# Transformer-style block: two gated FFNs, state-space and convolution branches, norms

A Trainium2 kernel in raw Bass, and a series of changes to it. Each change is traced through the code, then its result is given.

The kernel keeps the activations transposed in `XT` and runs a gated FFN, a mixing stage with a state-space branch and a depthwise convolution, a GLU, a pointwise and an output projection, a second FFN and a final norm. SP loads weights into the single raw buffers `Wraw` and `Draw`; ACT copies out a high part, DVE subtracts to get the low part, and PE sums three products of the parts in PSUM. GpSimd builds the state-space tables once, saves them to `d_tab`, and SP brings one block per mix trip back into `TAB`. Many columns of `TAB` are reused later, as norm scratch (`SQ`, `RS`, `NV`, `NT`) and as load buffers (`GAB`, `GBB`). Engines are ordered only by counting semaphores: `gu_full` and `gu_free` hand the `PU` banks between PE and their readers round by round, and `d_lo`, `w_lo`, `u_sb`, `ca_ld` and others guard the remaining buffers.

## The inputs

The reference program's inputs, by name, type and shape:

~~~text
x: float32 [1, 1024, 1024]
norm_ffn1_g: float32 [1, 1024]
w_ffn1_up: float32 [1, 1024, 5632]
w_ffn1_down: float32 [1, 2816, 1024]
norm_mix_g: float32 [1, 1024]
w_in: float32 [1, 1024, 5120]
ssm_a_re: float32 [1, 64, 64]
ssm_a_im: float32 [1, 64, 64]
ssm_log_dt: float32 [1, 64]
ssm_b_re: float32 [1, 64, 64, 16]
ssm_b_im: float32 [1, 64, 64, 16]
ssm_c_re: float32 [1, 64, 16, 64]
ssm_c_im: float32 [1, 64, 16, 64]
ssm_d: float32 [1, 1024]
w_ssm_glu: float32 [1, 1024, 2048]
conv_dw_w: float32 [1, 31, 1, 1024]
conv_dw_b: float32 [1, 1024]
conv_ln_g: float32 [1, 1024]
conv_ln_b: float32 [1, 1024]
w_conv_pw: float32 [1, 1024, 1024]
w_out: float32 [1, 1024, 1024]
norm_ffn2_g: float32 [1, 1024]
w_ffn2_up: float32 [1, 1024, 5632]
w_ffn2_down: float32 [1, 2816, 1024]
norm_final_g: float32 [1024]
~~~

## The kernel

This version passes the check below. Parts that the changes do not touch are left out, as marked.

~~~python
from contextlib import ExitStack
import math
import numpy as np
import concourse.bass as bass
from concourse import mybir
from concourse.alu_op_type import AluOpType as ALU
F32 = mybir.dt.float32
F32R = mybir.dt.float32r
I32 = mybir.dt.int32
ACT = mybir.ActivationFunctionType
P = 128
D = 1024
L = 1024
KT = D // P
DFF = ((8 * D // 3 + 127) // 128) * 128
FT = DFF // P
FI = FT // 2
HW = 512
J = 8
C = L // J
SG = 16
NS = 64
NG = D // SG
GQ = P // SG
PR = GQ // 2
NP = NG // 2
TAPS = 31
PAD = 4
ZB = 2 * J - 1
RMS_EPS = 1e-6
LN_EPS = 1e-5
GELU_A = 0.044715
GELU_S = 2.0 * math.sqrt(2.0 / math.pi)
RINT = 12582912.0
RSQRT_SEED = 1597463007.0
T_BAR, T_BAI = 0, PR * J * SG
T_CAR = 2 * PR * J * SG
T_CAI = T_CAR + PR * (J + 1) * SG
T_COS = T_CAI + PR * (J + 1) * SG
T_SIN = T_COS + PR * C
T_M8 = T_SIN + PR * C
T_ALL = T_M8 + PR
def pieces(x, bits, n):
    out = []
    for _ in range(n - 1):
        e = math.floor(math.log2(abs(x)))
        s = 2.0 ** (bits - 1 - e)
        v = math.floor(abs(x) * s) / s * (1 if x > 0 else -1)
        out.append(v)
        x -= v
    out.append(float(np.float32(x)))
    return out
class Count:
    def __init__(self, sem):
        self.sem, self.n = sem, 0
    def up(self, ins, by=1):
        ins.then_inc(self.sem, by)
        self.n += by
        return self.n
def build(nc, x, norm_ffn1_g, w_ffn1_up, w_ffn1_down, norm_mix_g, w_in, ssm_a_re, ssm_a_im, ssm_log_dt,
# ... lines 61 to 63 left out
    def sb(name, shape, dt=F32):
        return ctx.enter_context(nc.sbuf_tensor(name, shape, dt))
    def sem(name):
        return ctx.enter_context(nc.semaphore(name))
    def sems(name, n):
        return [sem(f"{name}{i}") for i in range(n)]
    def scratch(name, shape):
        return nc.dram_tensor(name, shape, F32).ap()
# ... lines 72 to 80 left out
    XT = sb("XT", [P, KT, L])
# ... lines 82 to 91 left out
    G = [sb(f"G{h}", [P, HW]) for h in range(2)]
    TAB = sb("TAB", [P, T_ALL])
    RT = sb("RT", [P, 2, PR, P])
    S = sb("S", [P, 2, PR, C + 1])
    TMP = sb("TMP", [P, 3, HW])
# ... lines 97 to 105 left out
    Z = xf[:, 0:ZB * (PAD + C)].rearrange("p (b c) -> p b c", b=ZB)
    o = ZB * (PAD + C)
    CV, UY, UGf, YC, MTf, KKf = [xf[:, o + i * L:o + (i + 1) * L] for i in range(6)]
    UG = UGf.rearrange("p (g c) -> p g c", g=GQ)
    MT = MTf.rearrange("p (g n) -> p g n", g=GQ)
    KK = KKf.rearrange("p (g n) -> p g n", g=GQ)
    nrm = TAB[:, 0:6 * HW].rearrange("p (a n) -> p a n", a=6)
    SQ, RS, NV, NT = [nrm[:, 0, :], nrm[:, 1, :]], [nrm[:, 2, :], nrm[:, 3, :]], nrm[:, 4, :], nrm[:, 5, :]
# ... lines 114 to 121 left out
    CT = sf[:, 0:2 * NP * SG].rearrange("p (a r i) -> p a r i", a=2, i=SG)
    Cnat = [rt, sf[:, 0:L]]
    PW = tf[:, 0:2 * NP * (J + 1)].rearrange("p (a t r) -> p a t r", a=2, t=J + 1)
    E0 = 2 * NP * (J + 1)
    EE = tf[:, E0:E0 + 14 * NP].rearrange("p (a e r) -> p a e r", a=2, e=7)
# ... lines 127 to 133 left out
    Q0 += 2 * PR * SG
    ctq = tf[:, Q0:Q0 + 2 * PR * SG].rearrange("p (a r i) -> p a r i", a=2, i=SG)
    assert Q0 + 2 * PR * SG <= 3 * HW
    frfi = sb("frfi", [P, 2, NP])
    Bsc = sb("Bsc", [P, PR * C // 2])
    dd = sb("dd", [SG, GQ, SG])
    BA = TAB[:, T_BAR:T_CAR].rearrange("p (a r n) -> p a r n", a=2, n=J * SG)
    CA = TAB[:, T_CAR:T_COS].rearrange("p (a r n) -> p a r n", a=2, n=(J + 1) * SG)
    COS, SIN = TAB[:, T_COS:T_SIN], TAB[:, T_SIN:T_M8]
    M8q = TAB[:, T_M8:T_ALL]
    GAB = TAB[:, 0:L]
    glb = [RT[:, :, :, :].rearrange("p a b c -> p (a b c)"), TMP[:, :, :].rearrange("p a n -> p (a n)")[:, 0:L]]
    GBB = [TAB[:, L:2 * L], TAB[:, 2 * L:3 * L]]
    MAB = glb
    wflat = Wraw[:, :, :, :].rearrange("p s k n -> p (s k n)")
    xs = fin = [wflat[:, 0:D], wflat[:, D:2 * D], Draw[:, :]]
    PU = [[ctx.enter_context(nc.psum_tensor(f"PU{h}{s}", [P, HW], F32)) for s in range(2)] for h in range(2)]
    PD = [ctx.enter_context(nc.psum_tensor(f"PD{b}", [P, HW], F32)) for b in range(4)]
    PUf = [PU[0][0], PU[0][1], PU[1][0], PU[1][1]]
    R_MIX = FT
    R_GLU = R_MIX + 2 * KT
    R_PW = R_GLU + KT
    R_OUT = R_PW + KT // 2
    R_FFN2 = R_OUT + KT // 2
    R_END = R_FFN2 + FT
    U_MIX, U_FFN2 = FT, FT + KT
    w_raw, w_hi, w_lo = sem("w_raw"), sem("w_hi"), sem("w_lo")
    d_raw, d_hi, d_lo = sem("d_raw"), sem("d_hi"), sem("d_lo")
    gu_full, gu_free = sems("gu_full", 2), sems("gu_free", 2)
    g_ready = sems("g_ready", 2)
    const = sem("const")
    passed = sem("passed")
    x_ld, x_full, x_evac = sems("x_ld", 3), sem("x_full"), sem("x_evac")
    row_ld, row_bc, row_tr, par_in, vec_in = sem("row_ld"), sem("row_bc"), sem("row_tr"), sem("par_in"), sem("vec_in")
    c_ld, c_tr, c_in, b_ld = sem("c_ld"), sem("c_tr"), sem("c_in"), sem("b_ld")
    dw_ld, dw_tr, dw_in = sem("dw_ld"), sem("dw_tr"), sem("dw_in")
    par_chain, par_done = sem("par_chain"), sem("par_done")
    tab_chain, tab_built, tab_saved = sem("tab_chain"), sem("tab_built"), sem("tab_saved")
    norms = {n: {k: sem(f"{n}_{k}") for k in ("sq", "used", "chain", "hn", "hi", "lo")}
             for n in ("nf1", "nmx", "nf2", "nfi")}
    ffns = {n: dict(ahi=sems(f"ahi{n}_", 2), alo=sems(f"alo{n}_", 2), full=sem(f"dfull{n}"),
                    free=sems(f"dfree{n}_", 4)) for n in (1, 2)}
    m = {k: sem("m_" + k) for k in (
        "x_saved ba_ld ca_ld rot_ld z z_rep conv cv_saved u_full0 u_full1 u_sb u_saved ug_ld rt_tr rt k_full k_sb k_d "
        "mt_ld delta rot chain y_full y_sb y_saved yc_ld gel gelu gelu_sig gelu_saved ga_w gb_w g_saved0 g_saved1 "
        "wq mt_zero s_zero gchain dd").split()}
    l = {k: sem("l_" + k) for k in (
        "ld sum_in mean cen chain sq var sig ln_sig aff").split()}
    b_ = {k: sem("b_" + k) for k in (
        "gl_ld gl_free gl_hi gl_lo ga_ld t t2 ma_saved p_hi p_lo gb_ld ma_ld m m2 m_hi m_lo xo_ld x xfin fin_tr fin_sb out_saved").split()}
    gl_ld, ma_saved, out_saved = sems("gl_ld", 2), sems("ma_saved", 2), sems("out_saved", 3)
    block = ctx.enter_context(nc.Block())
    cols = lambda w: w[0].rearrange("(k p) n -> p k n", p=P)
    x_rows = x[0].rearrange("(c j) d -> j c d", j=J)
    out_rows = out[0].rearrange("(c j) d -> j c d", j=J)
    hs = [slice(0, HW), slice(HW, L)]
    f32 = lambda ap: ap.bitcast(F32)
    def alone(eng):
        eng.sem_inc(passed, 1)
    @block.sync
    def _(sp):
        for j in range(J):
            if j >= 3:
                sp.wait_ge(x_full, 2 * (j - 2))
            sp.dma_start(xs[j % 3], x_rows[j]).then_inc(x_ld[j % 3], 16)
        def load_pair(src, col0, col1, raw_free):
            if raw_free is not None:
                sp.wait_ge(w_lo, raw_free)
            sp.dma_start(Wraw[:, 0], src[:, :, bass.ds(col0, P)]).then_inc(w_raw, 16)
            sp.dma_start(Wraw[:, 1], src[:, :, bass.ds(col1, P)]).then_inc(w_raw, 16)
        def load_unit(dst, src, raw_free):
            if raw_free is not None:
                sp.wait_ge(d_lo, raw_free)
                alone(sp)
            sp.dma_start(dst, src).then_inc(d_raw, 16)
        def ffn_loads(up, down, r0, u0, first):
            up, down = cols(up), down[0]
            if first:
                sp.wait_ge(x_full, 2 * J)
                load_pair(up, 0, DFF, None)
                load_unit(Draw[:, :], down[0:P, :], None)
                load_pair(up, P, DFF + P, 1)
                load_unit(Draw[:, :], down[P:2 * P, :], 1)
            with sp.Fori(1 if first else 0, FI) as i:
                for s in range(2):
                    load_pair(up, i * (2 * P) + s * P, i * (2 * P) + DFF + s * P, i * 2 + (r0 + s))
                    load_unit(Draw[:, :], down[bass.ds(i * (2 * P) + s * P, P), :], i * 2 + (u0 + s))
        ffn_loads(w_ffn1_up, w_ffn1_down, 0, 0, True)
        wi = cols(w_in)
        def mix_pair(q, s):
            r = q * 2 + (R_MIX + s)
            load_pair(wi, q * P + (1 + 2 * s) * D, q * P + (2 + 2 * s) * D, r)
        def mix_unit(q):
            load_unit(Draw[:, :].rearrange("p (k n) -> p k n", n=P), wi[:, :, bass.ds(q * P, P)], q + U_MIX)
        def glu_pair(p, r):
            load_pair(cols(w_ssm_glu), p * P, p * P + D, r)
# ... lines 230 to 234 left out
        for h in range(2):
            sp.dma_start(d_x[:, :, hs[h]].rearrange("k p n -> p k n"), XT[:, :, hs[h]]).then_inc(m["x_saved"], 16)
        sp.wait_ge(tab_saved, 16 * KT)
        sp.wait_ge(norms["nmx"]["lo"], 2 * KT)
        sp.dma_start(TAB[:, 0:T_CAR], d_tab[0, :, 0:T_CAR]).then_inc(m["ba_ld"], 16)
        def y_roundtrip(q):
            sp.wait_ge(m["y_sb"], q * 2 + 2)
            dst = d_y.rearrange("(g o) (t c) -> t o g c", g=GQ, t=J)
            for t in range(J):
                sp.dma_start(dst[t], UY[t * SG:(t + 1) * SG, :].rearrange("p (g c) -> p g c", g=GQ))\
                  .then_inc(m["y_saved"], 16)
            sp.wait_ge(m["y_saved"], q * (16 * J) + 16 * J)
            alone(sp)
            sp.wait_ge(m["gelu_saved"], q * 16)
            alone(sp)
            sp.dma_start(YC, d_y).then_inc(m["yc_ld"], 16)
        def gelu_store(q):
            sp.wait_ge(m["gelu"], q * 2 + 2)
            sp.dma_start(d_gelu[q] if isinstance(q, int) else d_gelu[bass.ds(q, 1)].rearrange("a p n -> (a p) n"), YC)\
              .then_inc(m["gelu_saved"], 16)
        def tile_of(t, q):
            return t[q] if isinstance(q, int) else t[bass.ds(q, 1)].rearrange("a p n -> (a p) n")
        def mix_loads(q, first, last):
            if last:
                glu_pair(0, R_GLU)
            else:
                mix_pair(q + 1, 0)
                mix_unit(q + 1)
            if not first:
                sp.wait_ge(m["rot"], q)
            sp.dma_start(TAB[:, T_COS:T_ALL], tile_of(d_tab, q)[:, T_COS:T_ALL]).then_inc(m["rot_ld"], 16)
            if last:
                glu_pair(1, R_GLU + 1)
            else:
                mix_pair(q + 1, 1)
            if not first:
                sp.wait_ge(m["y_full"], q)
            sp.dma_start(TAB[:, T_CAR:T_COS], tile_of(d_tab, q)[:, T_CAR:T_COS]).then_inc(m["ca_ld"], 16)
            if not first:
                y_roundtrip(q - 1)
            sp.wait_ge(m["u_sb"], q * 2 + 2)
            sp.dma_start(d_u, UY).then_inc(m["u_saved"], 16)
            sp.wait_ge(m["u_saved"], q * 16 + 16)
            src = d_u.rearrange("(g i) (j c) -> j i g c", g=GQ, j=J)
            for jr in range(J):
                sp.dma_start(UG[jr * SG:(jr + 1) * SG], src[J - 1 - jr]).then_inc(m["ug_ld"], 16)
            if not last:
                sp.wait_ge(m["k_full"], q + 1)
                sp.dma_start(TAB[:, 0:T_CAR], tile_of(d_tab, q + 1)[:, 0:T_CAR]).then_inc(m["ba_ld"], 16)
            sp.wait_ge(m["k_d"], q + 1)
            for jr in range(J):
# ... lines 286 to 290 left out
            for h in range(2):
                for n, dst in enumerate((d_ga, d_gb)):
                    if n == 0:
                        sp.wait_ge(m["ga_w"], q * 2 + (h + 1))
                    else:
                        sp.wait_ge(gu_free[h], q * 2 + (R_MIX + 2))
                    sp.dma_start(tile_of(dst, q)[:, hs[h]], G[n][:, :]).then_inc(m[f"g_saved{n}"], 16)
            sp.wait_ge(m["conv"], q * TAPS + TAPS)
# ... lines 299 to 309 left out
        def gelu_load(k):
            if k >= 2:
                sp.wait_ge(b_["gl_lo"], k - 1)
            sp.dma_start(glb[k % 2], d_gelu[k]).then_inc(gl_ld[k % 2], 16)
# ... lines 314 to 317 left out
        def glu_io(p):
            sp.wait_ge(b_["t"], p * 2)
            sp.dma_start(GAB, tile_of(d_ga, p)).then_inc(b_["ga_ld"], 16)
            for h in range(2):
                sp.wait_ge(b_["t"], p * 2 + (h + 1))
                sp.dma_start(tile_of(d_ma, p)[:, hs[h]], G[h][:, :]).then_inc(ma_saved[h], 16)
# ... lines 324 to 333 left out
        def pw_io(n):
            if n:
                sp.wait_ge(b_["m"], 4 * n)
            for a in range(2):
                sp.dma_start(GBB[a], d_gb[2 * n + a]).then_inc(b_["gb_ld"], 16)
                sp.dma_start(MAB[a], d_ma[2 * n + a]).then_inc(b_["gb_ld"], 16)
# ... lines 340 to 347 left out
        for n in range(KT // 2):
            if n == 0:
                sp.wait_ge(b_["m"], 4 * (KT // 2))
            else:
                sp.wait_ge(gu_free[1], R_OUT + n)
            for a in range(2):
                sp.dma_start(GBB[a], d_x[2 * n + a]).then_inc(b_["xo_ld"], 16)
            if n < 2:
                load_pair(wo, 2 * (n + 2) * P, (2 * (n + 2) + 1) * P, R_OUT + n + 2)
# ... lines 357 to 373 left out
    def _(pool):
        g = nc.gpsimd
        g.memset(ones[:, :], 1.0 / D).then_inc(const, 1)
        g.memset(ident[:, :], 0.0).then_inc(const, 1)
        pool.wait_ge(const, 2)
        g.affine_select(out=ident[:, :], in_=ident[:, :], compare_op=ALU.not_equal, fill=1.0, base=0,
                        pattern=[[-1, P]], channel_multiplier=1).then_inc(const, 1)
        n = 0
        def step(ins):
            nonlocal n
            ins.then_inc(tab_chain, 1)
            n += 1
            pool.wait_ge(tab_chain, n)
        def cmul(out_re, out_im, ar, ai, br, bi, t1, t2, do):
            do(g.tensor_tensor(t1, ar, br, ALU.mult))
            do(g.tensor_tensor(t2, ai, bi, ALU.mult))
            do(g.tensor_tensor(out_re, t1, t2, ALU.subtract))
            do(g.tensor_tensor(t1, ar, bi, ALU.mult))
            do(g.tensor_tensor(t2, ai, br, ALU.mult))
            do(g.tensor_tensor(out_im, t1, t2, ALU.add))
        pool.wait_ge(par_done, 1)
        pool.wait_ge(b_ld, 32)
        pool.wait_ge(c_in, 8)
        pool.wait_ge(norms["nf1"]["lo"], 2 * KT)
        fr = frfi[:, 0, :].unsqueeze(2).to_broadcast([P, NP, SG])
        fi = frfi[:, 1, :].unsqueeze(2).to_broadcast([P, NP, SG])
# ... lines 400 to 403 left out
        step(g.tensor_tensor(big[3], Bb[:, 0], fi, ALU.mult))
        step(g.tensor_tensor(Bb[:, 0], big[0], big[1], ALU.subtract))
        step(g.tensor_tensor(Bb[:, 1], big[2], big[3], ALU.add))
        base = n
        PER = 4 + 1 + 6 + 7 + 2 + 6 * 7
        with pool.Fori(0, KT) as q:
            n = 0
            def qstep(ins):
                nonlocal n
                ins.then_inc(tab_chain, 1)
                n += 1
                pool.wait_ge(tab_chain, q * PER + (base + n))
                if n in (17, 18, 19):
                    alone(pool)
            r4 = bass.ds(q * PR, PR)
            qstep(g.tensor_copy(pwq, PW[:, :, :, r4]))
            qstep(g.tensor_copy(eeq, EE[:, :, :, r4]))
            qstep(g.tensor_copy(bbq, Bb[:, :, r4, :]))
            qstep(g.tensor_copy(ctq, CT[:, :, r4, :]))
            pool.wait_ge(tab_saved, q * 16)
            qstep(g.tensor_copy(M8q, M8[:, r4]))
            pw_ = [[pwq[:, a, 0:nt, :].rearrange("p t r -> p r t").unsqueeze(3).to_broadcast([P, PR, nt, SG])
                    for a in range(2)] for nt in (J, J + 1)]
            def table(view, nt):
                return [view[:, a].rearrange("p r (t i) -> p r t i", i=SG) for a in range(2)]
            def wide(src, nt):
                return [src[:, a].unsqueeze(2).to_broadcast([P, PR, nt, SG]) for a in range(2)]
# ... lines 431 to 463 left out
            assert n == PER, n
            pool.dma_start(d_tab[bass.ds(q, 1)].rearrange("a p n -> (a p) n"), TAB[:, :]).then_inc(tab_saved, 16)
        pool.wait_ge(tab_saved, 16 * KT)
    @block.tensor
    def _(pe):
# ... lines 469 to 481 left out
        for n in range(4):
# ... lines 483 to 486 left out
            for t in range(4):
                last = tr(PD[(n + 1) % 4][:, t * P:(t + 1) * P], Cnat[n // 2][:, ((n % 2) * 4 + t) * P:((n % 2) * 4 + t + 1) * P],
                          ident[:, :])
            last.then_inc(c_tr, 1)
        for j in range(J):
            pe.wait_ge(x_ld[j % 3], 16 * (j // 3 + 1))
            for kh in range(2):
# ... lines 494 to 496 left out
                for k in range(4):
                    last = tr(PUf[n % 4][:, k * P:(k + 1) * P], xs[j % 3][:, (4 * kh + k) * P:(4 * kh + k + 1) * P],
                              ident[:, :])
                last.then_inc(x_full, 1)
        def norm_sums(name, r):
            nm = norms[name]
            if r:
                for h in range(2):
                    pe.wait_ge(gu_free[h], r)
            else:
                pe.wait_ge(x_evac, 2 * J)
            for n in range(2 * KT):
                pe.wait_ge(nm["sq"], n + 1)
                mm(PU[n // KT][0][:, :], ones[:, :], SQ[n % 2], start=n % KT == 0, stop=n % KT == KT - 1)\
                  .then_inc(nm["used"], 1)
        def pair_half(r, s, h, ready):
            if h == 0:
                pe.wait_ge(w_lo, r + 1)
            pe.wait_ge(gu_free[h], r)
            for k in range(KT):
                pe.wait_ge(*ready(k, h))
                for side in range(2):
                    o_ = PU[h][side][:, :]
                    mm(o_, Whi[s][:, side, k, :], Hhi[:, k, hs[h]], start=k == 0, stop=False)
                    mm(o_, Whi[s][:, side, k, :], Hlo[:, k, hs[h]], start=False, stop=False)
                    last = mm(o_, Wlo[s][:, side, k, :], Hhi[:, k, hs[h]], start=False, stop=k == KT - 1)
            last.then_inc(gu_full[h], 1)
        def ffn(n, r0, u0, ready):
            f = ffns[n]
            with pe.Fori(0, FI) as i:
                for s in range(2):
                    for h in range(2):
                        pair_half(i * 2 + (r0 + s), s, h, ready)
                pe.wait_ge(d_lo, i * 2 + (u0 + 2))
                for h in range(2):
                    pe.wait_ge(f["alo"][h], i * 2 + 2)
                    for d in range(KT):
                        b = (8 * h + d) % 4
                        pe.wait_ge(f["free"][b], i * 4 + (8 * h + d) // 4)
                        for s in range(2):
                            w = slice(d * P, (d + 1) * P)
                            mm(PD[b][:, :], Dhi[:, s, w], Ahi[:, s, hs[h]], start=s == 0, stop=False)
                            mm(PD[b][:, :], Dhi[:, s, w], Alo[:, s, hs[h]], start=False, stop=False)
                            last = mm(PD[b][:, :], Dlo[:, s, w], Ahi[:, s, hs[h]], start=False, stop=s == 1)
                        last.then_inc(f["full"], 1)
        norm_sums("nf1", 0)
        ffn(1, 0, 0, lambda k, h: (norms["nf1"]["lo"], KT * h + k + 1))
        norm_sums("nmx", R_MIX)
        mix_ready = lambda k, h: (norms["nmx"]["lo"], KT * h + k + 1)
        def s5_outputs(q):
            pe.wait_ge(m["mt_ld"], q * (16 * J) + 16 * J)
            pe.wait_ge(m["rot"], q + 1)
            for pr in range(PR):
                o_ = [PD[2 + g2][:, pr * P:(pr + 1) * P] for g2 in range(2)]
                half = [slice(NS * g2, NS * g2 + NS) for g2 in range(2)]
                for g2 in range(2):
                    mm(o_[g2], MT[:, 2 * pr + g2, :], UG[:, 2 * pr + g2, :], start=True, stop=False)
                for a in range(2):
                    for g2 in range(2):
                        last = mm(o_[g2], CA[half[g2], a, pr, SG:(J + 1) * SG], S[half[g2], a, pr, 0:C],
                                  start=False, stop=a == 1)
            last.then_inc(m["y_full"], 1)
        def mix(q, first):
            for h in range(2):
                pair_half(q * 2 + R_MIX, 0, h, mix_ready)
            if not first:
                s5_outputs(q - 1)
            pe.wait_ge(d_lo, q + (U_MIX + 1))
            if first:
                for b in range(4):
                    pe.wait_ge(ffns[1]["free"][b], 4 * FI)
            pe.wait_ge(m["k_sb"], q * 2)
            for h in range(2):
                for k in range(KT):
                    w = slice(k * P, (k + 1) * P)
                    mm(PD[h][:, :], Dhi[:, 0, w], Hhi[:, k, hs[h]], start=k == 0, stop=False)
                    mm(PD[h][:, :], Dhi[:, 0, w], Hlo[:, k, hs[h]], start=False, stop=False)
                    last = mm(PD[h][:, :], Dlo[:, 0, w], Hhi[:, k, hs[h]], start=False, stop=k == KT - 1)
                last.then_inc(m[f"u_full{h}"], 1)
            pe.wait_ge(m["ba_ld"], q * 16 + 16)
            pe.wait_ge(m["y_sb"], q * 2)
            for a in range(2):
                for pr in range(PR):
                    last = tr(PD[2 + a][:, pr * P:(pr + 1) * P], BA[:, a, pr, :], ident[:, :])
                last.then_inc(m["rt_tr"], 1)
            pe.wait_ge(m["ca_ld"], q * 16 + 16)
            pe.wait_ge(m["u_sb"], q * 2 + 2)
            alone(pe)
            for g2 in range(2):
                at = slice(NS * g2, NS * g2 + NS)
                for pr in range(PR):
                    for a in range(2):
                        last = mm(PD[g2][0:SG, pr * P:(pr + 1) * P], BA[at, a, pr, 0:SG], CA[at, a, pr, 0:J * SG],
                                  start=a == 0, stop=a == 1)
            last.then_inc(m["k_full"], 1)
            pair_half(q * 2 + (R_MIX + 1), 1, 0, mix_ready)
            pe.wait_ge(m["ug_ld"], q * (16 * J) + 16 * J)
            pe.wait_ge(m["rt"], q * 2 + 2)
            for g in range(GQ):
                at = slice(NS * (g % 2), NS * (g % 2) + NS)
                for a in range(2):
                    last = mm(PD[2 + a][at, (g // 2) * P:(g // 2 + 1) * P], RT[:, a, g // 2, at], UG[:, g, :],
                              start=True, stop=True)
            last.then_inc(m["delta"], 1)
            pair_half(q * 2 + (R_MIX + 1), 1, 1, mix_ready)
        mix(0, True)
# ... lines 603 to 605 left out
        def pairs(n, r0, lo):
            ready = lambda k, h: (lo, k + 1)
            with pe.Fori(0, n // 2) as i:
                for s in range(2):
                    for h in range(2):
                        pair_half(i * 2 + (r0 + s), s, h, ready)
        pairs(KT, R_GLU, b_["gl_lo"])
        pe.wait_ge(l["ld"], 16 * KT)
        pe.wait_ge(m["y_sb"], 2 * KT)
        for h in range(2):
            for k in range(KT):
                last = mm(PD[h][:, :], ones[:, :], XT[:, k, hs[h]], start=k == 0, stop=k == KT - 1)
            last.then_inc(l["mean"], 1)
        for n in range(2 * KT):
            pe.wait_ge(l["sq"], n + 1)
# ... lines 621 to 629 left out
        for j in range(J):
            pe.wait_ge(norms["nfi"]["hn"], KT * (j // 4 + 1))
            for kh in range(2):
# ... lines 633 to 635 left out
                for k in range(4):
                    last = tr(PD[n % 4][:, k * P:(k + 1) * P], XT[:, 4 * kh + k, j * P:(j + 1) * P], ident[:, :])
                last.then_inc(b_["fin_tr"], 1)
    @block.scalar
    def _(act):
# ... lines 641 to 657 left out
        fn(prow[:, 2, :].rearrange("r (a p) -> r a p", a=2), ldt[:, :].unsqueeze(2).to_broadcast([NP, 2, NS]),
           ACT.Copy).then_inc(row_bc, 1)
        act.wait_ge(row_tr, 5)
        act.wait_ge(dw_tr, KT)
        fn(par[:, :, :].rearrange("p a r -> p (a r)"), PD[0][:, 0:96], ACT.Copy).then_inc(par_in, 1)
        fn(vecs[:, :], PD[0][:, 96:96 + 7 * KT], ACT.Copy).then_inc(vec_in, 1)
        fn(dvec[:, :], PD[0][0:SG, 160:160 + NG], ACT.Copy).then_inc(vec_in, 1)
        fn(wdw[:, :, :].rearrange("p k t -> p (k t)"), PD[0][:, 256:256 + KT * TAPS], ACT.Copy).then_inc(dw_in, 1)
        act.wait_ge(c_tr, 4)
        for n in range(4):
            v = PD[(n + 1) % 4][:, :].rearrange("p (r a i) -> p a r i", a=2, i=SG)
            for g2 in range(2):
                at = slice(NS * g2, NS * g2 + NS)
                fn(CT[at, n // 2, (n % 2) * 16:(n % 2) * 16 + 16, :], v[at, g2], ACT.Copy).then_inc(c_in, 1)
        for a, b in enumerate((ssm_b_re, ssm_b_im)):
            act.dma_start(Bb[:, a], b[0].rearrange("(r a) p i -> (a p) r i", a=2)).then_inc(b_ld, 16)
        for n in range(2 * J):
            act.wait_ge(x_full, n + 1)
            fn(XT[:, 4 * (n % 2):4 * (n % 2) + 4, (n // 2) * P:(n // 2 + 1) * P],
               PUf[n % 4][:, :].rearrange("p (k c) -> p k c", c=P), ACT.Copy).then_inc(x_evac, 1)
        def split_pair(r, s, wait_used=True):
            act.wait_ge(w_raw, r * 32 + 32)
            if wait_used:
                act.wait_ge(gu_full[1], r - 1)
            fn(Whi[s][:, :, :, :], Wraw[:, :, :, :], ACT.Copy).then_inc(w_hi, 1)
        def split_unit(u, s, used, value):
            act.wait_ge(d_raw, u * 16 + 16)
            if used is not None:
                act.wait_ge(used, value)
            fn(Dhi[:, s, :], Draw[:, :], ACT.Copy).then_inc(d_hi, 1)
        def norm(name, xt_ready, split=True):
            nm = norms[name]
            for n in range(2 * KT):
                k, h = n % KT, n // KT
                act.wait_ge(*xt_ready(k, h))
                if n >= 2:
                    act.wait_ge(nm["used"], n - 1)
                fn(SQ[n % 2], XT[:, k, hs[h]], ACT.Square).then_inc(nm["sq"], 1)
            if split:
                for n in range(2 * KT):
                    act.wait_ge(nm["hn"], n + 1)
                    fn(Hhi[:, n % KT, hs[n // KT]], G[n % 2][:, :], ACT.Copy).then_inc(nm["hi"], 1)
        def ffn(n, r0, u0):
            f = ffns[n]
            act.wait_ge(norms["nf1" if n == 1 else "nf2"]["lo"], 2 * KT)
            def body(i, last):
                for s in range(2):
                    for h in range(2):
                        act.wait_ge(gu_full[h], i * 2 + (r0 + s + 1))
                        act.wait_ge(f["alo"][h], i * 2 + s)
                        fn(G[h][:, :], PU[h][0][:, :], ACT.Silu).then_inc(g_ready[h], 1)
                        if s == 0:
                            split_unit(i * 2 + (u0 + h), h, f["full"], i * 16)
                    if not last:
                        split_pair(i * 2 + (r0 + s + 2), s)
            with act.Fori(0, FI - 1) as i:
                body(i, False)
            body(FI - 1, r0 + FT == R_END)
# ... lines 716 to 721 left out
        def mix(q, first):
            r = q * 2 + R_MIX
            if first:
                act.wait_ge(norms["nmx"]["lo"], 2 * KT)
            for h in range(2):
                act.wait_ge(gu_full[h], r + 1)
                act.wait_ge(m[f"g_saved{h}"], q * 32)
                fn(G[h][:, :], PU[h][1][:, :], ACT.Sigmoid).then_inc(g_ready[h], 1)
                if h == 0:
                    if first:
                        split_unit(q + U_MIX, 0, ffns[1]["full"], 16 * FI)
                    else:
                        split_unit(q + U_MIX, 0, m["u_full1"], q)
            split_pair(r + 2, 0)
            if not first:
                act.wait_ge(m["y_full"], q)
                act.wait_ge(m["u_saved"], q * 16)
                evacuate_y()
            act.wait_ge(gu_free[0], r + 1)
            act.wait_ge(gu_free[1], r + 1)
            if first:
                act.wait_ge(m["mt_zero"], 2)
            fn(Z[:, 0:J - 1, PAD:PAD + C], Z[:, J:ZB, PAD - 1:PAD - 1 + C], ACT.Copy).then_inc(m["z_rep"], 1)
            for h in range(2):
                act.wait_ge(m[f"u_full{h}"], q + 1)
                act.wait_ge(m["y_saved"], q * (16 * J))
                if first:
                    act.wait_ge(m["x_saved"], 32)
                fn(UY[:, hs[h]], PD[h][:, :], ACT.Copy).then_inc(m["u_sb"], 1)
            for a in range(2):
                act.wait_ge(m["rt_tr"], q * 2 + (a + 1))
                fn(RT[:, a].rearrange("p r n -> p (r n)"), PD[2 + a][:, :], ACT.Copy).then_inc(m["rt"], 1)
            act.wait_ge(m["k_full"], q + 1)
            act.wait_ge(m["mt_ld"], q * (16 * J))
            for g2 in range(2):
                fn(KK[0:SG].rearrange("i (r a) n -> i a r n", a=2)[:, g2],
                   PD[g2][0:SG, :].rearrange("i (r n) -> i r n", n=P), ACT.Copy).then_inc(m["k_sb"], 1)
            if not first:
                gelu_sigmoid(q - 1)
            for h in range(2):
                act.wait_ge(gu_full[h], r + 2)
                for n in range(2):
                    if h == 0:
                        act.wait_ge(gu_free[n], r + 1)
                    else:
                        act.wait_ge(m[f"g_saved{n}"], q * 32 + 16)
                    fn(G[n][:, :], PU[h][n][:, :], ACT.Sigmoid).then_inc(m["ga_w"] if n == 0 else gu_free[h], 1)
            split_pair(r + 3, 1)
        def evacuate_y():
            for g2 in range(2):
                fn(UY.rearrange("p (r a c) -> p a r c", a=2, c=C)[:, g2], PD[2 + g2][:, :].rearrange("p (r c) -> p r c", c=C),
                   ACT.Copy).then_inc(m["y_sb"], 1)
        def gelu_sigmoid(q):
            for h in range(2):
                act.wait_ge(m["gel"], q * 2 + (h + 1))
                fn(TMP[:, h, :], TMP[:, h, :], ACT.Sigmoid, scale=GELU_S).then_inc(m["gelu_sig"], 1)
        mix(0, True)
        with act.Fori(1, KT) as q:
            mix(q, False)
        act.wait_ge(m["y_full"], KT)
        act.wait_ge(m["u_saved"], 16 * KT)
        evacuate_y()
        gelu_sigmoid(KT - 1)
        def split_h(src, ready, hi, used):
            act.wait_ge(gu_full[1], used)
            for k in range(KT):
                for w in ready(k):
                    act.wait_ge(*w)
                fn(Hhi[:, k, :], src(k), ACT.Copy).then_inc(hi, 1)
        split_h(lambda k: glb[k % 2], lambda k: [(gl_ld[k % 2], 16 * (k // 2 + 1))], b_["gl_hi"], R_GLU)
        for h in range(2):
            act.wait_ge(m[f"g_saved{h}"], 32 * KT)
        with act.Fori(0, KT // 2) as i:
            for s in range(2):
                for h in range(2):
                    act.wait_ge(gu_full[h], i * 2 + (R_GLU + s + 1))
                    act.wait_ge(ma_saved[h], i * 32 + s * 16)
                    fn(G[h][:, :], PU[h][1][:, :], ACT.Sigmoid).then_inc(g_ready[h], 1)
                split_pair(i * 2 + (R_GLU + s + 2), s)
        act.wait_ge(b_["t"], 2 * KT)
        for n in range(2 * KT):
            act.wait_ge(l["cen"], n + 1)
            if n >= 2:
                act.wait_ge(l["var"], n - 1)
            fn(SQ[n % 2], XT[:, n % KT, hs[n // KT]], ACT.Square).then_inc(l["sq"], 1)
        act.wait_ge(l["var"], 2 * KT)
        for n in range(2 * KT):
# ... lines 809 to 825 left out
        for n in range(2 * J):
            j = n // 2
            act.wait_ge(b_["fin_tr"], n + 1)
            if j >= 3:
                act.wait_ge(out_saved[j % 3], 16 * (j // 3))
            fn(fin[j % 3][:, (n % 2) * HW:(n % 2 + 1) * HW], PD[n % 4][:, :], ACT.Copy).then_inc(b_["fin_sb"], 1)
    @block.vector
    def _(dve):
# ... lines 834 to 836 left out
        def do(ins):
            nonlocal n_par
            ins.then_inc(par_chain, 1)
            n_par += 1
            dve.wait_ge(par_chain, n_par)
        def slot(i, e=8):
            return tmp12[:, i, 0:e, :]
# ... lines 844 to 941 left out
        def split_pair(r, s):
            dve.wait_ge(w_hi, r + 1)
            tt(Wlo[s][:, :, :, :], Wraw[:, :, :, :], f32(Whi[s][:, :, :, :]), ALU.subtract).then_inc(w_lo, 1)
        def split_unit(u, s):
            dve.wait_ge(d_hi, u + 1)
            tt(Dlo[:, s, :], Draw[:, :], f32(Dhi[:, s, :]), ALU.subtract).then_inc(d_lo, 1)
        def rsqrt(dst, src, eps, chain):
            def step(ins):
                dve.wait_ge(chain.sem, chain.up(ins))
            step(ts(NV, src, eps, None, ALU.add))
            step(ts(dst.bitcast(I32), NV.bitcast(I32), -0.5, RSQRT_SEED, ALU.mult, ALU.add))
            for _ in range(3):
                step(stt(NT, dst, -0.5, dst, ALU.mult, ALU.mult))
                step(tt(NT, NT, NV, ALU.mult))
                step(stt(dst, NT, 1.5, dst, ALU.add, ALU.mult))
        def norm(name, gain, split=True):
            nm = norms[name]
            chain = Count(nm["chain"])
            for h in range(2):
                dve.wait_ge(nm["used"], KT * (h + 1))
                rsqrt(RS[h], PU[h][0][:, :], RMS_EPS, chain)
                for k in range(KT + 1 if split else KT):
                    n = KT * h + k
                    if k < KT:
                        if split and n >= 2:
                            dve.wait_ge(nm["lo"], n - 1)
                        dst = G[n % 2][:, :] if split else XT[:, k, hs[h]]
                        stt(dst, XT[:, k, hs[h]], vecs[:, gain * KT + k:gain * KT + k + 1], RS[h], ALU.mult, ALU.mult)\
                            .then_inc(nm["hn"], 1)
                    if split and k >= 1:
                        dve.wait_ge(nm["hi"], n)
                        tt(Hlo[:, k - 1, hs[h]], G[(n - 1) % 2][:, :], f32(Hhi[:, k - 1, hs[h]]), ALU.subtract)\
                            .then_inc(nm["lo"], 1)
        def ffn(n, r0, u0, g0):
            f = ffns[n]
            def body(i, last):
                for s in range(2):
                    for h in range(2):
                        dve.wait_ge(g_ready[h], i * 2 + (g0 + s + 1))
                        tt(G[h][:, :], G[h][:, :], PU[h][1][:, :], ALU.mult).then_inc(gu_free[h], 1)
                        dve.wait_ge(gu_free[h], i * 2 + (r0 + s + 1))
                        dve.wait_ge(f["full"], i * 16)
                        v.tensor_copy(Ahi[:, s, hs[h]], G[h][:, :]).then_inc(f["ahi"][h], 1)
                        dve.wait_ge(f["ahi"][h], i * 2 + (s + 1))
                        tt(Alo[:, s, hs[h]], G[h][:, :], f32(Ahi[:, s, hs[h]]), ALU.subtract).then_inc(f["alo"][h], 1)
                        if s == 0:
                            split_unit(i * 2 + (u0 + h), h)
                    if not last:
                        split_pair(i * 2 + (r0 + s + 2), s)
                for h in range(2):
                    for d in range(KT):
                        z = 8 * h + d
                        dve.wait_ge(f["full"], i * 16 + (z + 1))
                        stt(XT[:, d, hs[h]], PD[z % 4][:, :], 0.5, XT[:, d, hs[h]], ALU.mult, ALU.add)\
                            .then_inc(f["free"][z % 4], 1)
            with dve.Fori(0, FI - 1) as i:
                body(i, False)
            body(FI - 1, r0 + FT == R_END)
# ... lines 1000 to 1010 left out
        ROT = 5 + 1 + 2 * PR + 6
        def taps(q, s0, s1):
            for s in range(s0, s1):
                z_ = Z[:, J - 1 - s % J:ZB - s % J, PAD - s // J:PAD - s // J + C]
                w_ = wq[:, TAPS - 1 - s:TAPS - s]
                if s == 0:
                    dve.wait_ge(m["z_rep"], q + 1)
                    dve.wait_ge(m["wq"], q * 3 + 3)
                    dve.wait_ge(m["cv_saved"], q * 16)
                    ts(CVb, z_, w_, wq[:, TAPS:TAPS + 1], ALU.mult, ALU.add).then_inc(m["conv"], 1)
                else:
                    dve.wait_ge(m["conv"], q * TAPS + s)
                    stt(CVb, z_, w_, CVb, ALU.mult, ALU.add).then_inc(m["conv"], 1)
        def gelu_in(q):
            dve.wait_ge(m["yc_ld"], q * 16 + 16)
            for h in range(2):
                t_ = TMP[:, h, :]
                tt(t_, YC[:, hs[h]], YC[:, hs[h]], ALU.mult).then_inc(m["gchain"], 1)
                dve.wait_ge(m["gchain"], q * 4 + (2 * h + 1))
                ts(t_, t_, GELU_A, 1.0, ALU.mult, ALU.add).then_inc(m["gchain"], 1)
                dve.wait_ge(m["gchain"], q * 4 + (2 * h + 2))
                tt(t_, t_, YC[:, hs[h]], ALU.mult).then_inc(m["gel"], 1)
        def gelu_out(q):
            for h in range(2):
                dve.wait_ge(m["gelu_sig"], q * 2 + (h + 1))
                tt(YC[:, hs[h]], YC[:, hs[h]], TMP[:, h, :], ALU.mult).then_inc(m["gelu"], 1)
# ... lines 1037 to 1063 left out
            def step(ins):
                nonlocal n
                ins.then_inc(m["chain"], 1)
                n += 1
                dve.wait_ge(m["chain"], q * ROT + n)
# ... lines 1069 to 1103 left out
        def split_h(src, hi, lo):
            for k in range(KT):
                dve.wait_ge(hi, k + 1)
                tt(Hlo[:, k, :], src(k), f32(Hhi[:, k, :]), ALU.subtract).then_inc(lo, 1)
        split_h(lambda k: glb[k % 2], b_["gl_hi"], b_["gl_lo"])
        with dve.Fori(0, KT // 2) as i:
            for s in range(2):
                for h in range(2):
                    dve.wait_ge(g_ready[h], i * 2 + (FT + KT + s + 1))
                    tt(G[h][:, :], G[h][:, :], PU[h][0][:, :], ALU.mult).then_inc(gu_free[h], 1)
                    dve.wait_ge(gu_free[h], i * 2 + (R_GLU + s + 1))
                    dve.wait_ge(b_["ga_ld"], i * 32 + (16 * s + 16))
                    tt(G[h][:, :], G[h][:, :], GAB[:, hs[h]], ALU.mult).then_inc(b_["t"], 1)
# ... lines 1117 to 1138 left out
        for n in range(KT // 2):
            dve.wait_ge(b_["gb_ld"], 64 * (n + 1))
            for h in range(2):
                dve.wait_ge(gu_full[h], R_PW + n + 1)
                for a in range(2):
                    tt(XT[:, 2 * n + a, hs[h]], GBB[a][:, hs[h]], PU[h][a][:, :], ALU.mult)\
                        .then_inc(b_["m2"] if a == 0 else gu_free[h], 1)
                dve.wait_ge(b_["m2"], 2 * n + h + 1)
                dve.wait_ge(gu_free[h], R_PW + n + 1)
                for a in range(2):
                    xt = XT[:, 2 * n + a, hs[h]]
                    tt(xt, xt, MAB[a][:, hs[h]], ALU.add).then_inc(b_["m"], 1)
            split_pair(R_PW + n + 2, n % 2)
        split_h(lambda k: XT[:, k, :], b_["m_hi"], b_["m_lo"])
        for n in range(KT // 2):
            dve.wait_ge(b_["xo_ld"], 32 * (n + 1))
            for h in range(2):
                dve.wait_ge(gu_full[h], R_OUT + n + 1)
                for a in range(2):
                    tt(XT[:, 2 * n + a, hs[h]], GBB[a][:, hs[h]], PU[h][a][:, :], ALU.add)\
                        .then_inc(b_["x"] if a == 0 else gu_free[h], 1)
            split_pair(R_OUT + n + 2, n % 2)
        for h in range(2):
            dve.wait_ge(gu_free[h], R_FFN2)
        norm("nf2", 2)
        ffn(2, R_FFN2, U_FFN2, FT + 2 * KT)
        norm("nfi", 3, False)
    ctx.close()
_INS = ["x", "norm_ffn1_g", "w_ffn1_up", "w_ffn1_down", "norm_mix_g", "w_in", "ssm_a_re", "ssm_a_im", "ssm_log_dt",
        "ssm_b_re", "ssm_b_im", "ssm_c_re", "ssm_c_im", "ssm_d", "w_ssm_glu", "conv_dw_w", "conv_dw_b", "conv_ln_g",
        "conv_ln_b", "w_conv_pw", "w_out", "norm_ffn2_g", "w_ffn2_up", "w_ffn2_down", "norm_final_g"]
def kernel(**inputs):
    import numpy as _np
    import concourse.bacc as _bacc
    from concourse import mybir as _mybir
    from concourse.bass_utils import run_bass_kernel_spmd as _run
    nc = _bacc.Bacc("TRN2", target_bir_lowering=False, num_devices=1)
    arrays, args = {}, []
    for name in _INS:
        a = _np.ascontiguousarray(inputs[name])
        arrays[f"in_{name}"] = a
        args.append(nc.dram_tensor(f"in_{name}", a.shape, _mybir.dt.from_np(a.dtype), kind="ExternalInput").ap())
    out = nc.dram_tensor("out", (1, L, D), F32, kind="ExternalOutput").ap()
# ... lines 1182 to 1185 left out
~~~

## The check

Each version is built for the chip and then run in the instruction-level simulator with its race detector on. The run must end, and the outputs must be finite and agree with the reference within bounds. A version can fail by a data race (a PSUM bank conflict among them), a semaphore race, a deadlock, NaN or inf, wrong values, a read of memory that it has not written, or a refusal by the build. The simulator fills memory that was never written with NaN and refuses most reads of bytes that still belong to an earlier tile.

## Change 1, to the kernel above

~~~diff
--- before.py
+++ after.py
@@ -1158,8 +1158,6 @@
                     tt(XT[:, 2 * n + a, hs[h]], GBB[a][:, hs[h]], PU[h][a][:, :], ALU.add)\
                         .then_inc(b_["x"] if a == 0 else gu_free[h], 1)
             split_pair(R_OUT + n + 2, n % 2)
-        for h in range(2):
-            dve.wait_ge(gu_free[h], R_FFN2)
         norm("nf2", 2)
         ffn(2, R_FFN2, U_FFN2, FT + 2 * KT)
         norm("nfi", 3, False)
~~~

The change removes the two `dve.wait_ge(gu_free[h], R_FFN2)` waits that stand on the vector engine before `norm("nf2", 2)`. Two things are to be checked: whether the wait on `nm["used"]` inside `norm` orders the engine's reads of `XT` after its own last writes there, and whether the writes of `XT` counted on `b_["x"]` rather than `gu_free` are ordered before those reads too.

For n = 3 the output loop writes `XT` tiles 6 and 7 with `tt(XT[:, 2 * n + a, hs[h]], ...)`. In `norm`, each `stt` that reads `XT` stands behind `dve.wait_ge(nm["used"], KT * (h + 1))`. The matmuls of `norm_sums` raise `used`, and for a non-zero round `pe.wait_ge(gu_free[h], r)` holds all of them, for both halves. Here r is 22 + 16 + 8 + 4 + 4 = 54: a lower round would let the `start=True` matmul overwrite `PU[0][0]` under the last adds, and increment 55 comes only in `ffn(2, R_FFN2, ...)`. So `used` at 8 already follows both 54th increments.

The a = 0 adds count on `b_["x"]`, the a = 1 adds on `gu_free[h]`. Per half, the a = 0 add is directly ahead of the a = 1 add on one in-order queue. The a = 1 add's completion is waited for, and that covers the a = 0 add ahead of it. Tile 6 is therefore ordered like tile 7.

Verdict: it passes the check.

Result: the version passed the check.

## Change 2, to the kernel above

This one passes the check and is taken as given; a later change starts from it.

~~~diff
--- before.py
+++ after.py
@@ -244,9 +244,7 @@
                 sp.dma_start(dst[t], UY[t * SG:(t + 1) * SG, :].rearrange("p (g c) -> p g c", g=GQ))\
                   .then_inc(m["y_saved"], 16)
             sp.wait_ge(m["y_saved"], q * (16 * J) + 16 * J)
-            alone(sp)
             sp.wait_ge(m["gelu_saved"], q * 16)
-            alone(sp)
             sp.dma_start(YC, d_y).then_inc(m["yc_ld"], 16)
         def gelu_store(q):
             sp.wait_ge(m["gelu"], q * 2 + 2)
@@ -413,8 +411,6 @@
                 ins.then_inc(tab_chain, 1)
                 n += 1
                 pool.wait_ge(tab_chain, q * PER + (base + n))
-                if n in (17, 18, 19):
-                    alone(pool)
             r4 = bass.ds(q * PR, PR)
             qstep(g.tensor_copy(pwq, PW[:, :, :, r4]))
             qstep(g.tensor_copy(eeq, EE[:, :, :, r4]))
~~~

## Change 3, on top of change 2

This one passes the check and is taken as given; later changes start from it.

~~~diff
--- before.py
+++ after.py
@@ -162,7 +162,6 @@
     gu_full, gu_free = sems("gu_full", 2), sems("gu_free", 2)
     g_ready = sems("g_ready", 2)
     const = sem("const")
-    passed = sem("passed")
     x_ld, x_full, x_evac = sems("x_ld", 3), sem("x_full"), sem("x_evac")
     row_ld, row_bc, row_tr, par_in, vec_in = sem("row_ld"), sem("row_bc"), sem("row_tr"), sem("par_in"), sem("vec_in")
     c_ld, c_tr, c_in, b_ld = sem("c_ld"), sem("c_tr"), sem("c_in"), sem("b_ld")
@@ -188,8 +187,6 @@
     out_rows = out[0].rearrange("(c j) d -> j c d", j=J)
     hs = [slice(0, HW), slice(HW, L)]
     f32 = lambda ap: ap.bitcast(F32)
-    def alone(eng):
-        eng.sem_inc(passed, 1)
     @block.sync
     def _(sp):
         for j in range(J):
@@ -204,7 +201,6 @@
         def load_unit(dst, src, raw_free):
             if raw_free is not None:
                 sp.wait_ge(d_lo, raw_free)
-                alone(sp)
             sp.dma_start(dst, src).then_inc(d_raw, 16)
         def ffn_loads(up, down, r0, u0, first):
             up, down = cols(up), down[0]
@@ -577,7 +573,6 @@
                 last.then_inc(m["rt_tr"], 1)
             pe.wait_ge(m["ca_ld"], q * 16 + 16)
             pe.wait_ge(m["u_sb"], q * 2 + 2)
-            alone(pe)
             for g2 in range(2):
                 at = slice(NS * g2, NS * g2 + NS)
                 for pr in range(PR):
~~~

## Change 4, on top of change 3

~~~diff
--- before.py
+++ after.py
@@ -1149,8 +1149,6 @@
                     tt(XT[:, 2 * n + a, hs[h]], GBB[a][:, hs[h]], PU[h][a][:, :], ALU.add)\
                         .then_inc(b_["x"] if a == 0 else gu_free[h], 1)
             split_pair(R_OUT + n + 2, n % 2)
-        for h in range(2):
-            dve.wait_ge(gu_free[h], R_FFN2)
         norm("nf2", 2)
         ffn(2, R_FFN2, U_FFN2, FT + 2 * KT)
         norm("nfi", 3, False)
~~~

The change drops the vector engine's loop of waits for `gu_free[h]` to reach `R_FFN2` between the output projection and `norm("nf2", 2)`. Two things are to be checked: whether the last adds into `XT`, on `b_["x"]` and `gu_free`, are complete before `norm` reads `XT`, and whether `nm["used"]` can reach its count only after `norm_sums` has seen `gu_free[h]` at `R_FFN2`.

The output loop runs n = 0 to 3 and gives each half two adds into `XT` per n. The a = 0 add counts on `b_["x"]`, 8 in all; the a = 1 add behind it counts on `gu_free[h]`, which climbs from 50 to 54, `R_FFN2`. `norm` reads `XT` in its `stt` behind `dve.wait_ge(nm["used"], KT * (h + 1))`. VectorE's queue is strict FIFO and an attached increment fires on completion, so the a = 1 add's increment covers the a = 0 add ahead of it. Once `gu_free[h]` at 54 stands behind `used`, both kinds of add are done.

`norm_sums` attaches `.then_inc(nm["used"], 1)` to its 16 matmuls and, for a non-zero round, first runs `pe.wait_ge(gu_free[h], r)` for h = 0 and 1. For `nf2` r is 54: less would overwrite `PU[0][0]` before the n = 3 add reads it, and a 55th increment waits for `ffn(2, R_FFN2, ...)`. So `used` reaches even 8 only after PE has seen both counts at 54, whose last increments are those of DVE's own n = 3 adds.

Verdict: it passes the check.

Result: the version passed the check.

## Change 5, on top of change 3

~~~diff
--- before.py
+++ after.py
@@ -143,7 +143,7 @@
     M8q = TAB[:, T_M8:T_ALL]
     GAB = TAB[:, 0:L]
     glb = [RT[:, :, :, :].rearrange("p a b c -> p (a b c)"), TMP[:, :, :].rearrange("p a n -> p (a n)")[:, 0:L]]
-    GBB = [TAB[:, L:2 * L], TAB[:, 2 * L:3 * L]]
+    GBB = [TAB[:, 0:L], TAB[:, L:2 * L]]
     MAB = glb
     wflat = Wraw[:, :, :, :].rearrange("p s k n -> p (s k n)")
     xs = fin = [wflat[:, 0:D], wflat[:, D:2 * D], Draw[:, :]]
@@ -538,15 +538,12 @@
         def s5_outputs(q):
             pe.wait_ge(m["mt_ld"], q * (16 * J) + 16 * J)
             pe.wait_ge(m["rot"], q + 1)
-            for pr in range(PR):
-                o_ = [PD[2 + g2][:, pr * P:(pr + 1) * P] for g2 in range(2)]
-                half = [slice(NS * g2, NS * g2 + NS) for g2 in range(2)]
-                for g2 in range(2):
-                    mm(o_[g2], MT[:, 2 * pr + g2, :], UG[:, 2 * pr + g2, :], start=True, stop=False)
-                for a in range(2):
-                    for g2 in range(2):
-                        last = mm(o_[g2], CA[half[g2], a, pr, SG:(J + 1) * SG], S[half[g2], a, pr, 0:C],
-                                  start=False, stop=a == 1)
+            for g in range(GQ):
+                pr, at = g // 2, slice(NS * (g % 2), NS * (g % 2) + NS)
+                o_ = PD[2 + g // 4][:, (g % 4) * P:(g % 4 + 1) * P]
+                mm(o_, MT[:, g, :], UG[:, g, :], start=True, stop=False)
+                mm(o_, CA[at, 0, pr, SG:(J + 1) * SG], S[at, 0, pr, 0:C], start=False, stop=False)
+                last = mm(o_, CA[at, 1, pr, SG:(J + 1) * SG], S[at, 1, pr, 0:C], start=False, stop=True)
             last.then_inc(m["y_full"], 1)
         def mix(q, first):
             for h in range(2):
@@ -727,7 +724,8 @@
             if not first:
                 act.wait_ge(m["y_full"], q)
                 act.wait_ge(m["u_saved"], q * 16)
-                evacuate_y()
+                for h in range(2):
+                    fn(UY[:, hs[h]], PD[2 + h][:, :], ACT.Copy).then_inc(m["y_sb"], 1)
             act.wait_ge(gu_free[0], r + 1)
             act.wait_ge(gu_free[1], r + 1)
             if first:
@@ -758,10 +756,6 @@
                         act.wait_ge(m[f"g_saved{n}"], q * 32 + 16)
                     fn(G[n][:, :], PU[h][n][:, :], ACT.Sigmoid).then_inc(m["ga_w"] if n == 0 else gu_free[h], 1)
             split_pair(r + 3, 1)
-        def evacuate_y():
-            for g2 in range(2):
-                fn(UY.rearrange("p (r a c) -> p a r c", a=2, c=C)[:, g2], PD[2 + g2][:, :].rearrange("p (r c) -> p r c", c=C),
-                   ACT.Copy).then_inc(m["y_sb"], 1)
         def gelu_sigmoid(q):
             for h in range(2):
                 act.wait_ge(m["gel"], q * 2 + (h + 1))
@@ -771,7 +765,8 @@
             mix(q, False)
         act.wait_ge(m["y_full"], KT)
         act.wait_ge(m["u_saved"], 16 * KT)
-        evacuate_y()
+        for h in range(2):
+            fn(UY[:, hs[h]], PD[2 + h][:, :], ACT.Copy).then_inc(m["y_sb"], 1)
         gelu_sigmoid(KT - 1)
         def split_h(src, ready, hi, used):
             act.wait_ge(gu_full[1], used)
@@ -1149,8 +1144,6 @@
                     tt(XT[:, 2 * n + a, hs[h]], GBB[a][:, hs[h]], PU[h][a][:, :], ALU.add)\
                         .then_inc(b_["x"] if a == 0 else gu_free[h], 1)
             split_pair(R_OUT + n + 2, n % 2)
-        for h in range(2):
-            dve.wait_ge(gu_free[h], R_FFN2)
         norm("nf2", 2)
         ffn(2, R_FFN2, U_FFN2, FT + 2 * KT)
         norm("nfi", 3, False)
~~~

The change moves `GBB` to the first `2 * L` columns of `TAB`, regroups the `s5_outputs` matmuls and `UY` copies by group, and removes the `gu_free` waits before `norm("nf2", 2)`. Two things are to be checked: whether that norm's `Square` writes into `SQ` come only after the last reads of `GBB[0]`, and whether each group's sum lies in the `PD` columns that its `UY` copy reads.

`GBB[0]` becomes `TAB[:, 0:L]`, the columns of `SQ[0]` and `SQ[1]`. The output adds read it up to tile 6, while each `Square` into `SQ` is held by `act.wait_ge(*xt_ready(k, h))`, whose semaphore and value are in the lines left out. This overlap may be a second hazard, but it lies after the whole mix stage, in which `s5_outputs` runs.

There `PD[2 + g // 4]` takes group g at columns (g % 4) * 128, and `fn(UY[:, hs[h]], PD[2 + h][:, :], ACT.Copy)` moves it to `UY` columns g * 128, so each sum is where its copy reads.

What decides is the bank. `CA[at, ...]` and `S[at, ...]` start at partition 0 for even g and 64 for odd g: two row tiles. The version it starts from gave half g2 its own bank, `PD[2 + g2]`. Now g = 0 and g = 1 both write 128 columns of `PD[2]` on all 128 partitions. The Trainium skill's page "PSUM — Partial Sum Buffer" makes software order different row tiles on one bank. The `for g` loop holds no semaphore wait and no drain, so the race detector takes these writes as unordered.

Verdict: it fails with a data race.

Result: the version failed with a data race.

~~~text
PsumBankConflict: PSUM bank conflict (core 0): PE WRITE(PD2) and the earlier PE WRITE(PD2) both use PSUM bank 6, partitions 0-31, and nothing orders them: the earlier instruction is PE instruction #3672 and engine PE is only synchronized with PE instructions through #3573. PSUM collision: two Tensor Engine matmuls from different row tiles (stationary operands at SBUF partitions 0 and 64, tiling mode 64x128) write the same PSUM bank quadrant (partitions 0-127 and 0-127) without ordering. The PE array runs different row tiles of one tiling mode concurrently; on trn2 this is NRT error 1004 (PSUM_COLLISION) at 4 or more fp32 columns per matmul and silently wrong sums at 1-2 columns. Order the two with a semaphore wait, or put them on different banks. (neuron-cc's scheduler fences such pairs, in a pass concourse does not run; Tile serializes the accesses to each PSUM bank.)
[cut]
~~~
